# A change to a kernel

A Trainium2 kernel in Tile. Each change is traced through the code before it is run; then its result is given, and at the end why.

## The inputs

From the reference program:

~~~python
D_MODEL = 1024
BATCH = 1
SEQ = 256
DEPTH = 2
HEAD_DIM = 64
MIX_WIDTH = D_MODEL
DIFF_WIDTH = MIX_WIDTH // 2
DIFF_HEADS = DIFF_WIDTH // (2 * HEAD_DIM)
SWA_WIDTH = MIX_WIDTH - DIFF_WIDTH
SWA_Q_HEADS = SWA_WIDTH // HEAD_DIM
SWA_KV_HEADS = 2
SWA_GROUP = SWA_Q_HEADS // SWA_KV_HEADS
WINDOW = 128
BLOCK = 128
D_FF = ((8 * D_MODEL // 3 + 127) // 128) * 128
ROPE_THETA = 10000.0
ALPHA = (2.0 * DEPTH) ** 0.25
BETA = (8.0 * DEPTH) ** -0.25
LN_EPS = 1e-5
RMS_EPS = 1e-5
DQ = DIFF_HEADS * 2 * HEAD_DIM
DK = DIFF_HEADS * 2 * HEAD_DIM
DV = DIFF_HEADS * 2 * HEAD_DIM
SQ = SWA_Q_HEADS * HEAD_DIM
SK = SWA_KV_HEADS * HEAD_DIM
SV = SWA_KV_HEADS * HEAD_DIM
IN_COLS = DQ + DK + DV + SQ + SK + SV
CHUNK = 64
D_A = D_MODEL // 2
S5_H = 16
S5_G = D_A // S5_H
S5_P = 64
DT_MIN = 1e-3
DT_MAX = 1e-1
D_B = D_MODEL - D_A
POOL_WINDOWS = (2, 4, 8, 16)
POOL_GROUPS = len(POOL_WINDOWS)
POOL_C = D_B // POOL_GROUPS
SB_HEADS = 16
SB_HEAD_DIM = D_MODEL // SB_HEADS
TOP_K = 2
def setup_inputs(seed=0):
    out = dict(first_inputs(seed))
    for name, value in second_inputs(seed + 1).items():
        if name != "x":
            out[name + "_2"] = value
    return out
def setup_inputs(seed=0):
    import zlib
    import numpy as np
    out = dict(_drawn_inputs(seed))
    spreads = {}
    factors = {'swa_sink': 8.0,
     's5_lambda_re_2': 8.0,
     's5_b_im_2': 2.894,
     's5_c_re_2': 2.69,
     's5_c_im_2': 3.368,
     'ln_ffn_g_2': 3.963}
    for name, (base, spread) in spreads.items():
        noise = np.random.default_rng([zlib.crc32(name.encode()), seed]).standard_normal(out[name].shape)
        drawn = base * np.exp(spread * noise) if base else spread * noise
        out[name] = jnp.asarray(drawn.astype(out[name].dtype))
    for name, factor in factors.items():
        out[name] = (out[name] * factor).astype(out[name].dtype)
    return out
~~~

## The kernel

This version passes the check below. Parts that the changes do not touch are left out, as marked.

~~~python
import math
from contextlib import ExitStack
import concourse.bass as bass
import concourse.tile as tile
from concourse import mybir
from concourse._compat import with_exitstack
F32 = mybir.dt.float32
F32R = mybir.dt.float32r
BF16 = mybir.dt.bfloat16
I32 = mybir.dt.int32
AF = mybir.ActivationFunctionType
ALU = mybir.AluOpType
# ... lines 13 to 27 left out
class Ring:
    def __init__(self, loads):
# ... lines 30 to 34 left out
        self.done = set()
    def add_pool(self, pool, n, upto=None, tag="ring", left=None):
        self.pools.append([pool, n, [], upto, tag, left])
    def drop_pool(self, pool):
        self.pools = [q for q in self.pools if q[0] is not pool]
    def pump(self):
        while len(self.tiles) < len(self.loads):
            i = len(self.tiles)
            for q in self.pools:
                while q[2] and q[2][0] in self.done:
                    q[2].pop(0)
                if len(q[2]) < q[1] and (q[3] is None or i < q[3]) and q[5] != 0:
# ... lines 47 to 51 left out
            if q[5] is not None:
# ... lines 53 to 60 left out
    def free(self, i):
        self.done.add(i)
        self.pump()
class K:
# ... lines 65 to 85 left out
        return self.ps.tile([P, 512], F32, tag=tag, name="bank_" + tag, bufs=4)
    def evac(self, dst, src):
        self.flip ^= 1
        if self.flip:
            self.nc.scalar.copy(dst, src)
        else:
            self.nc.vector.tensor_copy(dst, src)
    def split(self, hi, lo, src):
        self.nc.scalar.copy(hi, src)
        self.nc.vector.tensor_sub(lo, src, f(hi))
    def sm(self, n, tag):
        return self.lp.tile([P, n], F32, tag="s_" + tag, name="s_" + tag, bufs=3)
    def setup(self):
        nc, I, cp = self.nc, self.I, self.cp
        C = self.consts
        ct = cp.tile([P, NC0], F32, name="consts")
        self.x = self.xp.tile([P, 2, D], F32, tag="x", name="x")
        xin = I["x"].rearrange("b (t p) d -> p (b t) d", p=P)
        nc.scalar.dma_start(ct[:, 0:P], C[:, 0:P])
        nc.sync.dma_start(self.x[:, 0], xin[:, 0])
        self.load_x1 = lambda: nc.sync.dma_start(self.x[:, 1], xin[:, 1])
        self.load_consts = lambda: nc.scalar.dma_start(ct[:, P:], C[:, P:NC0])
        o = 0
        def cut(n):
            nonlocal o
            o += n
            return ct[:, o - n:o]
        self.ident = cut(128)
        self.lowstrict = cut(128)
        self.ones = cut(128)
        self.negtri = cut(128)
        self.rotT = cut(128)
        self.inv = cut(1)
        self.mhalf = cut(8)
        self.gmask = cut(2)
        self.negones = cut(128)
        self.iota64 = cut(64)
        self.desc = cut(16)
        assert o == NC0
    def warm_up(self, n):
        if n == 2:
            self.zeros = self.sp.tile([P, 512], F32, tag="qs", name="zeros", bufs=3)
            self.nc.vector.memset(self.zeros, 0.0)
        b = self.bank()
        for i in range(n):
            self.nc.tensor.matmul(b, self.zeros[:, 0:P], self.zeros, start=(i == 0), stop=(i == n - 1))
    def half_consts(self):
        t = self.cp.tile([P, 4, P], BF16, name="hconsts")
        m = self.sp.tile([P, 4, P], F32, tag="qs", name="masks", bufs=3)
        self.nc.scalar.dma_start(m[:, 0:3], self.consts[:, NC0:NC0 + 384])
        for i in range(4):
            self.nc.gpsimd.tensor_copy(t[:, i], m[:, i] if i < 3 else self.ident)
        self.maskA, self.maskB, self.cmask, self.ident16 = (t[:, i] for i in range(4))
    def transposes_in(self, x, tt):
        nc = self.nc
        for b in range(2):
            pt = self.bank()
            for k in range(4):
                kk = 4 * b + k
                nc.tensor.transpose(pt[:, k * P:(k + 1) * P], x[:, tt, kk * P:(kk + 1) * P], self.ident)
            pv = pt.rearrange("p (k t) -> p k t", k=4)
            hi = self.xh[:, 4 * b:4 * b + 4, tt * P:(tt + 1) * P]
            lo = self.xl[:, 4 * b:4 * b + 4, tt * P:(tt + 1) * P]
            nc.scalar.copy(hi, pv)
            nc.vector.tensor_sub(lo, pv, f(hi))
    def plain_transposes_in(self, x, tt):
        for b in range(2):
            pt = self.bank()
            for k in range(4):
                kk = 4 * b + k
                self.nc.tensor.transpose(pt[:, k * P:(k + 1) * P], x[:, tt, kk * P:(kk + 1) * P], self.ident)
            self.evac(self.xT[:, 4 * b:4 * b + 4, tt * P:(tt + 1) * P], pt.rearrange("p (k t) -> p k t", k=4))
    def new_plain_xT(self, xT=None):
        self.xT = xT or self.xp.tile([P, 8, 256], F32, tag="xh", name="xT")
    def new_xT(self):
        self.xh = self.xp.tile([P, 8, 256], F32R, tag="xh", name="xh")
        self.xl = self.xp.tile([P, 8, 256], F32R, tag="xl", name="xl")
    def load_ln(self, g, b):
        t = self.lp.tile([P, 2, D], F32, tag="lnrow", name="lnrow", bufs=1)
        self.nc.gpsimd.dma_start(t[:, 0], dram(g, 0, [[0, P], [1, D]]))
# ... lines 166 to 172 stand in the diff
        if src is None:
            src = x
        else:
            alpha = 1.0
        self.mark("ln")
        turn = self.transposes_in
        if transposed == "plain":
            self.new_plain_xT(xT)
            turn = self.plain_transposes_in
        elif transposed:
            self.new_xT()
        RD = 1.0 / math.sqrt(D)
        T = [dict(s=self.sm(2, "ln"), q=self.sm(2, "lq"), m0=self.sm(1, "m0"), mu=self.sm(1, "mu"),
                  d=self.sm(1, "ld"), rs=self.sm(1, "rs")) for _ in range(2)]
        hc = [slice(0, 512), slice(512, 1024)]
        def resid(tt):
            t = T[tt]
            t["r"] = self.lp.tile([P, D], F32, tag="lnr", name="lnr", bufs=1)
            for h in range(2):
                V.scalar_tensor_tensor(t["r"][:, hc[h]], src[:, tt, hc[h]], alpha, acc[tt][h],
                                       op0=ALU.mult, op1=ALU.add, accum_out=t["s"][:, h:h + 1])
                if h == 0:
                    V.tensor_scalar(t["m0"], t["s"][:, 0:1], -RD / 512, None, op0=ALU.mult)
            V.tensor_scalar(t["mu"], t["s"][:, 0:1], t["s"][:, 1:2], -1.0 / D, op0=ALU.add, op1=ALU.mult)
        def stats(tt):
            t = T[tt]
            for h in range(2):
                jk = self.lp.tile([P, 512], BF16, tag="lnj", name="lnj", bufs=1)
                nc.scalar.activation(jk, t["r"][:, hc[h]], AF.Square, bias=t["m0"], scale=RD,
                                     accum_out=t["q"][:, h:h + 1])
            G.tensor_scalar(t["d"], t["m0"], -1.0 / RD, t["mu"], op0=ALU.mult, op1=ALU.add)
            G.tensor_tensor(t["d"], t["d"], t["d"], op=ALU.mult)
            G.tensor_scalar(t["d"], t["d"], -1.0, eps, op0=ALU.mult, op1=ALU.add)
            G.tensor_scalar(t["d"], t["d"], t["q"][:, 0:1], t["q"][:, 1:2], op0=ALU.add, op1=ALU.add)
            G.tensor_tensor(t["rs"], t["d"], self.mhalf[:, 0:1], op=ALU.pow)
            V.scalar_tensor_tensor(x[:, tt], t["r"], t["mu"], row[:, 0], op0=ALU.add, op1=ALU.mult)
        def scale(tt):
            for h in range(2):
                V.scalar_tensor_tensor(x[:, tt, hc[h]], x[:, tt, hc[h]], T[tt]["rs"], row[:, 1, hc[h]],
                                       op0=ALU.mult, op1=ALU.add)
                if store is not None:
# ... lines 214 to 230 stand in the diff
        if transposed:
            turn(x, 1)
        if done is not None:
            done(1)
    def mark(self, label):
        if self.marks is not None:
            self.marks.append((self.nc.get_next_instruction_name(), label))
    def dump(self, i):
        if self.dbg is not None:
            self.nc.gpsimd.dma_start(self.dbg[i].rearrange("(t p) d -> p t d", p=P), self.x)
    def colunit(self, parts, lo_engs=None):
        hi, lo = self.upools[self.ucount % len(self.upools)]()
        self.ucount += 1
        engs = lo_engs or (self.nc.vector,)
        for i, (sel, src) in enumerate(parts):
            self.nc.scalar.copy(sel(hi), src)
            engs[i % len(engs)].tensor_sub(sel(lo), src, f(sel(hi)))
        return hi, lo
    def unit_pool(self, pool, tags=("ch", "cl"), bufs=1):
        return lambda: tuple(pool.tile([P, 2, 8, P], F32R, tag=t, name="unit", bufs=bufs) for t in tags)
    def rowunit(self, src, lo_eng=None):
        hi = self.sp.tile([P, D], F32R, tag="rh", name="rh", bufs=2)
        lo = self.sp.tile([P, D], F32R, tag="rl", name="rl", bufs=2)
        self.nc.scalar.copy(hi, src)
        (lo_eng or self.nc.vector).tensor_sub(lo, src, f(hi))
        return hi, lo
    def S(self, out, unit, m):
        hi, lo = unit
        for k in range(8):
            a, b = hi[:, m, k, :], lo[:, m, k, :]
            self.nc.tensor.matmul(out, a, self.xh[:, k, :], start=(k == 0), stop=False)
            self.nc.tensor.matmul(out, a, self.xl[:, k, :], start=False, stop=False)
            self.nc.tensor.matmul(out, b, self.xh[:, k, :], start=False, stop=(k == 7))
    def T(self, acc, st, unit, first, last, tts=(0, 1), hs=(0, 1)):
        sh, sl = st
        hi, lo = unit
        mm = self.nc.tensor.matmul
        for tt in tts:
            a, b = sh[:, tt * P:(tt + 1) * P], sl[:, tt * P:(tt + 1) * P]
            for h in hs:
                cols = slice(512 * h, 512 * h + 512)
                mm(acc[tt][h], a, hi[:, cols], start=first, stop=False)
                mm(acc[tt][h], a, lo[:, cols], start=False, stop=False)
                mm(acc[tt][h], b, hi[:, cols], start=False, stop=last)
    def new_acc(self):
        return [[self.bank("acc") for _ in range(2)] for _ in range(2)]
    def ffn_loads(self, w_in, w_out, first=False):
        L = []
        src = lambda c0, n: w_in[:, c0:c0 + n].rearrange("(k p) c -> p k c", p=P)
        if first:
            halves = []
            def gate(t):
                halves.append(t.rearrange("p (k c) -> p k c", k=8))
                self.nc.sync.dma_start(halves[0][:, :, 0:P], src(0, P))
            def up(t):
                halves.append(t.rearrange("p (k c) -> p k c", k=8))
                self.nc.sync.dma_start(halves[1][:, :, 0:P], src(DFF, P))
                self.load_x1()
                for i in range(2):
                    self.nc.sync.dma_start(halves[i][:, :, P:2 * P], src(DFF * i + P, P))
            L += [gate, up]
        for j in range(11):
            for off in (() if first and j == 0 else (0, DFF)):
                L.append(lambda t, j=j, off=off: self.nc.sync.dma_start(
                    t.rearrange("p (k c) -> p k c", k=8),
                    w_in[:, off + 256 * j:off + 256 * j + 256].rearrange("(k p) c -> p k c", p=P)))
            L.append(lambda t, j=j: self.nc.sync.dma_start(
                t.rearrange("p (r c) -> p r c", r=2),
                w_out[256 * j:256 * j + 256, :].rearrange("(r p) c -> p r c", p=P)))
        return L
    def proj_T(self, out, unit, tt):
        hi, lo = unit
        mm = self.nc.tensor.matmul
        sl = slice(tt * P, tt * P + P)
        for b in range(2):
            ks = range(4 * b, 4 * b + 4)
            for k in ks:
                mm(out, self.xh[:, k, sl], hi[:, :, k, :], start=(k == 0), stop=False)
                mm(out, self.xh[:, k, sl], lo[:, :, k, :], start=False, stop=False)
            for k in ks:
                mm(out, self.xl[:, k, sl], hi[:, :, k, :], start=False, stop=(k == 7))
    def T_skew(self, acc, sts, units, first, last):
        n = len(units)
        for tt in range(2):
            for h in range(2):
                for j in range(n):
                    self.T(acc, sts[j], units[j], first and j == 0, last and j == n - 1, tts=(tt,), hs=(h,))
# ... lines 318 to 343 left out
        def second():
            self.pre.append(self.ffn_cols(1, (self.nc.vector, self.nc.gpsimd)))
        return first, second
    def plain_pre(self):
        def first():
            self.pre = [self.plain_unit((self.nc.vector, self.nc.gpsimd))]
        def second():
            self.pre.append(self.plain_unit((self.nc.vector, self.nc.gpsimd)))
        return first, second
    def head(self, j):
        if j == 0:
            self.hb = []
        b = self.bank()[:, :256]
        self.proj_T(b, self.pre[j], 0)
        self.hb.append(b)
    def ffn(self, row, next_pre, hooks={}):
        nc = self.nc
        self.mark("ffn")
        sp = self.sp
        acc = None
        rows = {}
        queue = []
        new_g = lambda: sp.tile([P, 2, 256], F32R, tag="rt", name="gg", bufs=3)
        new_s = lambda: sp.tile([P, 2, 256], F32, tag="qs", name="sg", bufs=3)
        def split_g(gg, cols, src):
            nc.scalar.copy(gg[:, 0, cols], src)
            nc.vector.tensor_sub(gg[:, 1, cols], src, f(gg[:, 0, cols]))
        def down(last=False):
            nonlocal acc
            i, gg = queue.pop(0)
            if acc is None:
                acc = self.new_acc()
            self.T(acc, (gg[:, 0], gg[:, 1]), rows.pop(i), i == 0, last)
            if i + 2 < NF:
                rows[i + 2] = self.ffn_rows(i + 2)
        u = list(self.pre)
        g2 = [new_g() for _ in range(2)]
        tok = {}
        def head(j, tt, fresh=False):
            if tt == 0 and not fresh:
                b = self.hb[j]
            else:
                b = self.bank()[:, :256]
                self.proj_T(b, u[j], tt)
            sg = new_s()
            s, g = sg[:, 0, :P], sg[:, 1, :P]
            nc.scalar.activation(s, b[:, 0:P], AF.Silu)
            nc.vector.tensor_mul(g, s, b[:, P:256])
            tok[j, tt] = g
        def head_tr(j, tt):
            b = self.bank()[:, :P]
            nc.tensor.transpose(b, tok.pop((j, tt)), self.ident)
            split_g(g2[j], slice(tt * P, tt * P + P), b)
        head(0, 0)
        head(1, 0)
        rows[0] = self.ffn_rows(0)
        head_tr(0, 0)
        head(0, 1)
        head_tr(1, 0)
        nxt = self.ffn_cols(2)
        head(1, 1)
        rows[1] = self.ffn_rows(1)
        head_tr(0, 1)
        queue += [(0, g2[0]), (1, g2[1])]
        for i in range(2, NF - 1):
            unit = nxt
            nxt = self.ffn_cols(i + 1)
            pg = self.bank()
            for m in range(2):
                self.S(pg[:, m * 256:m * 256 + 256], unit, m)
            if i == 2:
                head_tr(1, 1)
            sg = new_s()
            s, g = sg[:, 0], sg[:, 1]
            nc.scalar.activation(s, pg[:, 0:256], AF.Silu)
            nc.vector.tensor_mul(g, s, pg[:, 256:512])
            gg = new_g()
            split_g(gg, slice(0, 256), g)
            queue.append((i, gg))
            while len(queue) > (2 if i == 2 else 1):
# ... lines 424 to 443 stand in the diff
        nc.scalar.dma_start(pi, dram(self.I["positions"], 0, [[0, P], [1, 256]]))
        ang = wk.tile([P, 256], F32, name="ang")
        nc.vector.tensor_copy(ang, pi)
        nc.vector.tensor_scalar(ang, ang, self.inv, None, op0=ALU.mult)
        yield
        self.cos = wk.tile([P, 256], F32, name="cos")
        self.sin = wk.tile([P, 256], F32, name="sin")
        for _ in self.sincos_steps(self.sin, self.cos, ang, wk):
            yield
        self.cosq = wk.tile([P, 256], F32, name="cosq")
        self.sinq = wk.tile([P, 256], F32, name="sinq")
        nc.vector.tensor_scalar(self.cosq, self.cos, 0.125, None, op0=ALU.mult)
        nc.vector.tensor_scalar(self.sinq, self.sin, 0.125, None, op0=ALU.mult)
        while True:
            yield
    def sincos(self, sin, cos, ang, pool):
        for _ in self.sincos_steps(sin, cos, ang, pool):
            pass
    def sincos_steps(self, sin, cos, ang, pool):
        nc = self.nc
        n = sin.shape[-1]
        k = pool.tile([sin.shape[0], n], F32, tag="sck", name="sck", bufs=1)
        MAGIC = 12582912.0
        nc.vector.tensor_scalar(k, ang, 1.0 / TWO_PI, None, op0=ALU.mult)
        nc.vector.tensor_scalar(k, k, MAGIC, None, op0=ALU.add)
        nc.vector.tensor_scalar(k, k, -MAGIC, None, op0=ALU.add)
        for c in (6.28125, 0.0019350051879882812, 3.0199159819567e-07):
            nc.vector.scalar_tensor_tensor(ang, k, -c, ang, op0=ALU.mult, op1=ALU.add)
        yield
        PI = 3.1415925
        nc.vector.tensor_scalar(ang, ang, PI, -PI, op0=ALU.min, op1=ALU.max)
        nc.scalar.activation(sin, ang, AF.Sin)
        yield
        nc.vector.tensor_scalar(k, ang, math.pi / 2, TWO_PI, op0=ALU.is_gt, op1=ALU.mult)
        nc.vector.tensor_sub(k, ang, k)
        nc.vector.tensor_scalar(k, k, math.pi / 2, None, op0=ALU.add)
        nc.vector.tensor_scalar(k, k, PI, -PI, op0=ALU.min, op1=ALU.max)
        nc.scalar.activation(cos, k, AF.Sin)
    def mixer_const_loads(self):
        nc, I, cp = self.nc, self.I, self.cp
        q = nc.gpsimd.dma_start
        self.lv, self.gcol, self.sink = [], [], []
        for l in range(2):
            lv = self.wk.tile([P, 256], F32, name=f"lv{l}")
            q(lv, dram(I["diff_lambda"], l * 256, [[0, P], [1, 256]]))
            gc = cp.tile([P, 1], F32, name=f"gcol{l}")
            q(gc, dram(I["diff_subln_g"], l * 128, [[1, P], [1, 1]]))
            sk = cp.tile([P, 8], F32, name=f"sink{l}")
            q(sk, dram(I["swa_sink"], l * 8, [[0, P], [1, 8]]))
            self.lv.append(lv)
            self.gcol.append(gc)
            self.sink.append(sk)
    def mixer_consts(self):
        nc, G, cp = self.nc, self.nc.gpsimd, self.cp
        self.neglam, self.nsink = [], []
        for l in range(2):
            lv, e = self.lv[l], cp.tile([P, 2], F32, name=f"lam{l}")
            v4 = lv.rearrange("p (a b) -> p a b", a=4)
            G.tensor_mul(v4[:, 0:3:2], v4[:, 0:3:2], v4[:, 1:4:2])
            nc.vector.tensor_reduce(e, v4[:, 0:3:2], AX.X, ALU.add)
            self.neglam.append(e)
            G.tensor_scalar(self.gcol[l], self.gcol[l], 1.0 - self.lam_init(l), None, op0=ALU.mult)
            ns = cp.tile([P, 8], F32, name=f"nsink{l}")
            G.tensor_scalar(ns, self.sink[l], -1.0, None, op0=ALU.mult)
            self.nsink.append(ns)
    def lam_init(self, l):
        return 0.8 - 0.6 * math.exp(-0.3 * l)
    def mixer_lambda(self, l):
        e = self.neglam[l]
        nl = self.cp.tile([P, 1], F32, name=f"nlam{l}")
        self.nc.scalar.activation(e, e, AF.Exp)
        self.nc.gpsimd.tensor_sub(nl, e[:, 1:2], e[:, 0:1])
        self.nc.gpsimd.tensor_scalar(nl, nl, -self.lam_init(l), None, op0=ALU.add)
        self.neglam[l] = nl
    def mixer_loads(self, l):
        nc = self.nc
        w_in, w_out = self.I["w_in"][l], self.I["w_out"][l]
        L = []
        for c0 in (2048, 1536, 1792, 0, 512, 256, 768, 1024, 1280):
            L.append(lambda t, c0=c0: nc.sync.dma_start(
# ... lines 524 to 538 left out
    def plain_unit(self, lo_engs=None):
        i, W = self.ring.take()
        W = W.rearrange("p (k m c) -> p m k c", k=8, m=2)
        if lo_engs is None:
# ... lines 543 to 670 left out
    def mixer(self, l, row, next_pre):
# ... lines 672 to 774 left out
        first = lambda b, un: self.T(acc, (ys[0][:, b, :], ys[1][:, b, :]), un, b == 0, False)
# ... lines 776 to 781 left out
        acc = self.new_acc()
        first(0, r0)
        g2 = self.rows_units()
        r2 = next(g2)
# ... lines 786 to 788 left out
        r3 = next(g2)
# ... lines 790 to 835 left out
        for tt in range(2):
            for b in range(2):
                self.T(acc, y(b), units[b], False, False, tts=(tt,))
        next_pre[0]()
        g = self.rows_units()
        units = [next(g), next(g)]
        next_pre[1]()
        self.T_skew(acc, [y(2), y(3)], units, False, True)
        self.layer_norm(acc, False, row, done=self.head)
# ... lines 845 to 889 left out
    def s5_params(self, tp):
# ... lines 891 to 978 left out
        def transposed(dst, src, scale=None):
# ... lines 980 to 982 left out
            if scale is None:
# ... lines 984 to 1051 left out
    def s5_layer(self, wk, sc, projected, row, head, scanned):
# ... lines 1053 to 1108 left out
        def turn(src, i):
            n = pair(i)[0]
            bc = lambda t: t[:, n:n + 5:4, None, :].to_broadcast([P, 2, 2, P])
            p = self.sp.tile([P, 2, 2, P], F32, tag="rt", name="s5p", bufs=3)
            q = sc.tile([P, 2, 2, P], F32, tag="s5q", name="s5q", bufs=2)
            V.tensor_mul(p, src, bc(self.tc_))
            V.tensor_mul(q, src, bc(self.ts_))
            return p, q
        def turned_in(i):
            p, q = turn(xb.pop(i), i)
# ... lines 1119 to 1121 left out
        def scan(i):
# ... lines 1123 to 1127 left out
            p, q = turn(z, i)
# ... lines 1129 to 1189 left out
        acc = None
        def trow(r):
            nonlocal acc
            acc = acc or self.new_acc()
            self.T(acc, (ph[:, r], pl[:, r]), rows.pop(r), r == 0, False)
# ... lines 1195 to 1207 left out
        for i, (c, tt) in enumerate(((0, 0), (0, 1), (1, 0))):
# ... lines 1209 to 1236 left out
        head.load(self.sp, "rt", 3)
# ... lines 1238 to 1286 left out
        for q in range(2):
            self.T(acc, y(q), units[q], False, False)
        g = self.rows_units()
        units = [next(g), next(g)]
        head.pre()
        self.T_skew(acc, [y(2), y(3)], units, False, True)
        self.layer_norm(acc, False, row, "plain", done=head.done, mid=head.mid)
# ... lines 1294 to 1314 left out
    def pair_loads(self, l, pr, last=False):
        es = (2 * pr, 2 * pr + 1)
        L = [self.w13_load(l, e, n, kh) for n in ("moe_w1_2", "moe_w3_2") for kh in range(2) for e in es]
        if last:
# ... lines 1319 to 1330 left out
    def moe_loads(self, l):
        ple = self.ple_loads(l)
        L = ple[:1]
        before = {2: ple[1], 3: ple[2], 4: ple[3], 5: ple[4]}
        for pr in range(9):
# ... lines 1336 to 1340 left out
            if pr in before:
                L.append(before[pr])
        return L
    def moe_head(self, l):
        nc = self.nc
        mm = nc.tensor.matmul
        class H:
# ... lines 1348 to 1358 left out
            def proj(h, tt):
# ... lines 1360 to 1370 left out
                def rest():
                    for c, op in zip(cs, ops):
                        nc.scalar.activation(self.ple[:, tt, c], op, AF.Copy, scale=0.5)
                return rest
            def mid(h):
                return h.proj(0)
            def logits(h, tt):
                for k in range(8):
                    mm(h.rb[:, 16 * tt:16 * tt + 16], self.xT[:, k, tt * P:tt * P + P], self.rw[:, k],
                       start=(k == 0), stop=(k == 7))
            def done(h, tt):
# ... lines 1382 to 1452 left out
    def gather(self, wk, q, early=None):
# ... lines 1454 to 1457 left out
        for tt in range(2):
            nc.vector.tensor_tensor(oh[:, tt], self.iota64[:, None, :].to_broadcast([P, 4, 64]),
                                    self.pos[:, tt, es, None].to_broadcast([P, 4, 64]), op=ALU.is_equal)
        if early is None:
            early = [self.xsplit(wk, k) for k in range(XS)]
        for tt in range(2):
            nc.gpsimd.tensor_mul(og[:, tt], f(oh[:, tt]), self.gate[:, tt, es, None].to_broadcast([P, 4, 64]))
        def products():
            xg = wk.tile([P, 8, 256], F32, tag=f"xg{q % 2}", name="xg", bufs=1)
            for kp in range(4):
                b = self.bank()
                for k in (2 * kp, 2 * kp + 1):
                    xs = early[k] if k < len(early) else self.xsplit(wk, k)
# ... lines 1471 to 1496 left out
        for tt in range(2):
            ohp = f(oh[:, tt].rearrange("p e s -> p (e s)")[:, c0:c0 + 128])
            nc.tensor.transpose(tb[:, tt * P:tt * P + P], ohp, self.ident)
        for tt in range(2):
# ... lines 1501 to 1510 left out
    def pair_down(self, wk, up, get, last=False):
# ... lines 1512 to 1518 left out
        def products():
            yb = [self.bank() for _ in range(2)]
            for fh in range(2):
                by_half = last and fh == 1
# ... lines 1523 to 1543 left out
    def combine(self, acc, dn, first, last):
        yh, yl, ohT = dn
        for h in range(2):
            for tt in range(2):
                cs = slice(512 * h, 512 * h + 512)
                for i, y in enumerate((yh, yl)):
                    self.nc.tensor.matmul(acc[tt][h], ohT[:, tt * P:tt * P + P], y[:, cs],
                                          start=(first and i == 0), stop=(last and i == 1))
    def gate_unit(self):
# ... lines 1553 to 1558 left out
        for tt in range(2):
            for k in range(8):
                nc.tensor.matmul(b[:, 256 * tt:256 * tt + 256], self.xT[:, k, tt * P:tt * P + P], W[:, k],
# ... lines 1562 to 1571 left out
    def moe(self, l, wk, load_row, last=False, done=None, tail=None):
# ... lines 1573 to 1578 left out
        rest = h.proj(1)
        next(steps)
        early = [self.xsplit(wk, k, t, nc.gpsimd) for k, t in enumerate(("xs", "xs", "hs", "hs", "hT", "hT"))]
        rest()
# ... lines 1583 to 1585 left out
        ga = self.gather(wk, 0, early)()
        next(steps)
        self.mark("moe:pairs")
        acc = None
        up, dn, gn = None, None, None
        for pr in range(9):
            if pr == 6:
                row = load_row()
# ... lines 1594 to 1598 left out
            if prev is not None:
                down = self.pair_down(wk, prev, self.ring_get, pr == 8)
                if dn is not None:
# ... lines 1602 to 1604 left out
            if gn is not None:
# ... lines 1606 to 1608 left out
        self.mark("moe:end")
        self.combine(acc, dn, False, True)
        self.moe_rest(l, wk)
        if last:
            self.layer_norm(acc, False, row, transposed=False, src=self.ple, store=done)
        else:
            self.layer_norm(acc, False, row, "plain", self.ple, done, xT=self.sb_xT(wk, "xg0"))
# ... lines 1616 to 1656 left out
    def sb_head(self, tt):
# ... lines 1658 to 1663 left out
        for k in range(8):
            nc.tensor.matmul(self.v0b[:, 256 * tt:256 * tt + 256], self.xT[:, k, tt * P:tt * P + P], W[:, k],
# ... lines 1666 to 1682 left out
        self.new_xT()
        for t in range(2):
            xt, xh, xl = (a[:, :, t * P:t * P + P] for a in (self.xT, self.xh, self.xl))
            nc.scalar.copy(xh, xt)
            (nc.gpsimd, nc.vector)[t].tensor_sub(xl, xt, f(xh))
    def sb_layer(self, wk, sc, projected, row, head, scored):
# ... lines 1689 to 1767 left out
        done = [0]
        def advance(n):
            for _ in range(n):
                h = done[0]
                done[0] += 1
# ... lines 1773 to 1791 left out
        head.load(wk, "pp", 2)
# ... lines 1793 to 1795 left out
        acc = self.new_acc()
        y = lambda q: (yh[:, q, :], yl[:, q, :])
        for u in range(3):
            g = self.rows_units()
            for q in (2 * u, 2 * u + 1):
                self.T(acc, y(q), next(g), q == 0, False)
# ... lines 1802 to 1805 left out
        head.pre()
        self.T_skew(acc, [y(6), y(7)], units, False, True)
        self.layer_norm(acc, False, row, "plain", done=head.done, mid=head.mid)
NX = (3, 3)
XS = 4
def build(ctx, tc, I, consts, out, dbg=None, stop=None, start=0):
# ... lines 1812 to 1846 left out
    with ExitStack() as c1:
# ... lines 1848 to 1850 left out
        with ExitStack() as cr, ExitStack() as c2:
# ... lines 1852 to 1854 left out
            k.new_xT()
            if start == 0:
# ... lines 1857 to 1861 left out
                k.head(0)
                k.transposes_in(k.x, 1)
                k.head(1)
# ... lines 1865 to 1870 left out
            if start == 0:
                first = {}
                def early():
                    k.load_consts()
                    k.half_consts()
                    first["row"] = rows(0, 0)
# ... lines 1877 to 1879 left out
                hooks = {2: early, 4: step, 5: step, 6: step, 7: step, 8: step, 9: k.mixer_consts}
                for l in range(2):
                    k.ffn((lambda: first["row"]) if l == 0 else rows(l, 0), k.mixer_pre(), hooks if l == 0 else {})
# ... lines 1883 to 1888 left out
        if start <= 1:
# ... lines 1890 to 1892 left out
            with ExitStack() as c3:
# ... lines 1894 to 1899 left out
                else:
# ... lines 1901 to 1904 left out
                    for j in range(2):
                        k.head(j)
# ... lines 1907 to 1915 left out
    def moe(l, last):
        with ExitStack() as c1:
            wk = k.pool(c1, "mo")
            k.upools = [A]
            if start == 2 + 2 * l:
# ... lines 1921 to 1924 left out
                h.mid()()
                k.new_plain_xT()
                for tt in range(2):
                    k.plain_transposes_in(k.x, tt)
                    h.done(tt)
# ... lines 1930 to 1934 left out
            def store(tt, cs):
                nc.sync.dma_start(out[0, tt * P:tt * P + P, cs], k.x[:, tt, cs])
            k.moe(l, wk, lambda: k.load_ln(I["ln_ffn_g_2"][l], I["ln_ffn_b_2"][l]), last, store if last else k.sb_head)
# ... lines 1938 to 1944 left out
    if start <= 3:
        with ExitStack() as c1:
# ... lines 1947 to 1955 left out
            if start == 3:
                k.new_plain_xT(k.sb_xT(wk, "sbxT"))
                k.ucount = 0
                for tt in range(2):
                    k.plain_transposes_in(k.x, tt)
# ... lines 1961 to 1965 left out
def make_consts():
# ... lines 1967 to 1983 left out
    g2 = (i // 16) % 2
    gmask = np.stack([g2 == 0, g2 == 1], axis=1) * 1.0
# ... lines 1986 to 1993 left out
    return np.ascontiguousarray(np.concatenate(
        [ident, lowstrict, ones, negtri, R.T, inv, mhalf, gmask, -ones, iota64, desc, maskA, maskB, cmask] + pool,
# ... lines 1996 to 2029 left out
~~~

## The check

Each version is built for the chip and then run in the instruction-level simulator with its race detector on. The run must end, and the outputs must be finite and agree with the reference within bounds. A version can fail by a data race, a semaphore race, a deadlock, NaN or inf, wrong values, a read of memory that it has not written, or a refusal by the build. The simulator fills memory that was never written with NaN and refuses most reads of bytes that still belong to an earlier tile. Tile gives a tile its slot at its first write; tiles of one tag take their slots in the order in which the code first writes them, while other ready work may be reordered; a deadlock over slots is found when the kernel is built.

## Change 1, to the kernel above

~~~diff
--- before.py
+++ after.py
@@ -166,7 +166,7 @@
         self.nc.gpsimd.dma_start(t[:, 1], dram(b, 0, [[0, P], [1, D]]))
         return t
     def layer_norm(self, acc, half, row, transposed=True, src=None, done=None, mid=None, xT=None,
-                   store=None, early=False):
+                   store=None, over=None):
         nc, x = self.nc, self.x
         V, G = nc.vector, nc.gpsimd
         alpha, eps = (2 * ALPHA, 4 * EPS) if half else (ALPHA, EPS)
@@ -214,17 +214,23 @@
                     store(tt, hc[h])
         resid(0)
         stats(0)
-        if early:
+        if over is None:
+            rest = mid() if mid is not None else None
+            resid(1)
             scale(0)
-        rest = mid() if mid is not None else None
-        resid(1)
-        if not early:
+            stats(1)
+            if rest is not None:
+                rest()
+            if transposed:
+                turn(x, 0)
+        else:
+            over[0]()
             scale(0)
-        stats(1)
-        if rest is not None:
-            rest()
-        if transposed:
+            over[1]()
             turn(x, 0)
+            over[2]()
+            resid(1)
+            stats(1)
         if done is not None:
             done(0)
         scale(1)
@@ -424,20 +430,24 @@
                 down()
             if i in hooks:
                 hooks[i]()
-        next_pre[0]()
         u[0] = nxt
         g2[0] = new_g()
         _, gg = queue.pop()
         before, last = rows.pop(NF - 2), rows.pop(NF - 1)
-        part = lambda g, r, tt, h, end: self.T(acc, (g[:, 0], g[:, 1]), r, False, end, (tt,), (h,))
-        for tt in range(2):
-            head(0, tt, fresh=True)
-            part(gg, before, tt, 0, False)
-            head_tr(0, tt)
-            part(gg, before, tt, 1, False)
+        def part(g, r, tt, end):
             for h in range(2):
-                part(g2[0], last, tt, h, True)
-        self.layer_norm(acc, True, row() if callable(row) else row, done=self.head, mid=next_pre[1], early=True)
+                self.T(acc, (g[:, 0], g[:, 1]), r, False, end, (tt,), (h,))
+                if h == 0 and not end:
+                    head_tr(0, tt)
+        def over0():
+            head(0, 1, fresh=True)
+            part(gg, before, 1, False)
+        head(0, 0, fresh=True)
+        part(gg, before, 0, False)
+        next_pre[0]()
+        part(g2[0], last, 0, True)
+        self.layer_norm(acc, True, row() if callable(row) else row, done=self.head,
+                        over=(over0, next_pre[1], lambda: part(g2[0], last, 1, True)))
     def rope_tables(self):
         nc, wk = self.nc, self.wk
         pi = wk.tile([P, 256], I32, name="posi")
~~~

### Trace

1. The diff, hunk by hunk.
 - Signature: `early=False` becomes `over=None`.
 - Body of `layer_norm`: the `over is None` branch covers calls without `over`. The `else` branch runs `over[0]`, `scale(0)`, `over[1]`, `turn(x, 0)`, `over[2]`, `resid(1)`, `stats(1)`. It touches `x`, the `T` statistics, `lnr` (one slot), the PSUM `acc` banks and `xh`/`xl`.
 - Tail of `ffn`: `next_pre[0]()` moves later. `part` now loops over `h` and calls `head_tr` itself. The token-half-1 work `head(0, 1, fresh=True)`, `part(gg, before, 1, False)` and `part(g2[0], last, 1, True)` moves into callbacks run inside `layer_norm`. It touches ring tiles, `rt` and `qs` tiles, rotating banks and the four `acc` banks.

2. The `over is None` branch first. Calls without `early` formerly ran `mid`, `resid(1)`, `scale(0)`, `stats(1)`, `rest`, `turn`. The new branch issues the same sequence. The only printed call with `early=True` was the one in `ffn`, and it now passes `over`. Other printed calls (`self.layer_norm(acc, False, row, done=self.head)`, `self.layer_norm(acc, False, row, "plain", done=head.done, mid=head.mid)`, and the `store` and `xT` ones) carry no `early`, so their behaviour is unchanged.

3. The rewritten `part`. For `part(gg, before, 0, False)`: h=0 runs `T` on `acc[0][0]` with `gg`, then `head_tr(0, 0)` pops `tok[0, 0]` (set by `head(0, 0, fresh=True)`), then h=1 runs on `acc[0][1]`. For `part(g2[0], last, 0, True)`: `not end` is false, so there is no second transpose, and it reads `g2[0]` columns 0:128, which `split_g(g2[j], slice(tt * P, tt * P + P), b)` wrote. The six matmuls per tt have `first=False`, and `stop` falls only on the last. The order of sums in each bank matches the old code, so nothing is lost for token half 0.

4. PSUM groups across the callbacks. `resid(0)` reads `acc[0][0]` and `acc[0][1]`, whose last matmuls precede `layer_norm`. Matmuls for `acc[1][h]` are issued inside `over0` and `over[2]`, and `resid(1)` comes after `over[2]`. Each `acc` tile is its own [P, 512] F32 bank, 2 KiB, so a read of `acc[0]` and a write of `acc[1]` lie in different banks, and the Trainium skill's PSUM page confines collisions to one bank and quadrant. This order is sound.

5. Single-slot tiles. `lnr` has `bufs=1`: `t["r"]` for tt=0 is last read by the `scalar_tensor_tensor` that ends `stats(0)`, and the second `lnr` is first written in `resid(1)`. All readers of the first precede that in the code, so its release does not depend on the second. `lnj` is written and dropped within `stats`. No cycle shows here.

6. `over[1]` is `next_pre[1]`, and its return value is now ignored. The printed `second` functions only do `self.pre.append(...)` and return None, so no `rest` callback is lost in those. The body of `mixer_pre` is left out apart from what is printed around it, so its ring order cannot be traced in full.

7. What does `head(0, 1, fresh=True)` read when it runs inside `over0`? In `head`, with tt=1, the branch is `self.proj_T(b, u[j], tt)`. `proj_T` reads `self.xh[:, k, sl]` and `self.xl[:, k, sl]`, with `sl = slice(128, 256)`, for k = 0..7. These are attributes looked up at the call, not captured when `ffn` began.

8. Which tile is `self.xh` at that point? The `layer_norm` call in `ffn` passes no `transposed`, so it takes the default `transposed=True`. Near its top stands
 `elif transposed: self.new_xT()`,
 and `new_xT` does `self.xh = self.xp.tile([P, 8, 256], F32R, tag="xh", name="xh")` and the same for `xl`. That happens before `resid(0)`, so before `over[0]()`. In the old code both `head(0, tt, fresh=True)` calls came before `self.layer_norm(...)` and read the previous pair, filled by the layer's input transposes. Now tt=0 still reads the old pair, while tt=1 reads the new one.

9. Is anything written to the new pair before that read? The writers are in `transposes_in`: `nc.scalar.copy(hi, pv)` and `nc.vector.tensor_sub(lo, pv, f(hi))`, with columns `tt * P:(tt + 1) * P`. In the new branch `turn(x, 0)` follows `over[1]()` and fills columns 0:128. Columns 128:256 are filled by `turn(x, 1)`, after `done(0)` and `scale(1)`. At the time of `over0` no instruction has written any byte of either tile. The first matmul, `mm(out, self.xh[:, 0, 128:256], hi[:, :, 0, :], start=True...)`, therefore reads a tile without a first write, hence without a slot of its own.

10. Can scheduling rescue it? The read precedes the write in the code, so no read-after-write dependency on `turn(x, 1)` is recorded. Making that write come first would also be circular: `x[:, 1]` after normalisation needs `resid(1)`, which needs `acc[1]`, which needs this head. So no order gives the read its proper data. Even if the bytes happened to be the old pair's slot, they would be bytes of another tile.

11. Other ends, briefly. The `over[2]` lambda uses `g2[0]` and `last`, both bound earlier and not rebound. `done(0)` calls `self.head(0)`, whose `proj_T` for tt=0 reads columns 0:128 of the new pair after `turn(x, 0)`, which is right. Moving `next_pre[0]()` past `part(gg, before, 0, False)` changes only when its units are taken; the ring lines are partly left out.

12. Weighing. The fault in steps 7 to 9 is certain in each `ffn` pass that is built, beginning with the first layer. It is met as a PSUM matmul reading never-written `xh` columns 128:256, before any output could carry NaN. A builder refusal or a slot deadlock from a tile read before its first write is conceivable, but no printed line shows it. NaN or wrong values would only be the consequence. The forecast is a failure by a read of memory never written or belonging to an earlier tile.

Verdict before the run: it reads memory that it has not written, or goes out of bounds (chance of passing: 3 in 100).

### Result

The version read memory that it had not written, or went out of bounds.

~~~text
RuntimeError: Attempt to read data for sbuf tensor xh_1968 (id: 206) accessed memory that's potentially conflicting with
  - xh_105 (line 161, id: 13)
~~~

## Trying a fix

Steps 8 and 9 found this: `xh_1968` is the new pair that `over0` reads unwritten. `xh_105`, made at line 161 in `new_xT`, is an earlier tile on those bytes. The repair must keep `self.xh` and `self.xl` on the filled pair until `over[0]()` has been issued.

~~~diff
--- before.py
+++ after.py
@@ -180,5 +180,5 @@
             self.new_plain_xT(xT)
             turn = self.plain_transposes_in
-        elif transposed:
+        elif transposed and over is None:
             self.new_xT()
         RD = 1.0 / math.sqrt(D)
@@ -226,4 +226,5 @@
         else:
             over[0]()
+            self.new_xT()
             scale(0)
             over[1]()
~~~

`head(0, 1, fresh=True)` now reads the filled pair, and `turn(x, 0)` writes the new one after that last read in code order. `over[2]` reads only `g2[0]` and `last`, so no later callback printed here needs the old pair. No tile or byte is added. The remaining risk is the left-out ring, row-unit and mixer unit code, where the moved `next_pre[0]()` and the longer-lived `last` could hide a slot cycle. Chance of passing: 88 in 100.

The patched version passed the check.

In the patched code the filled pair stays bound through `over[0]()`, and the passing run bears out that the early rebinding was the fault; the patched version was not run on a chip. The word "must" before the patch is too strict: handing the old pair to the projection in `over0` would also keep its reads on the filled tiles. The patch cures the fault and keeps the whole change. It gives up generality: the `else` branch calls `self.new_xT()` whatever `transposed` is, and a "plain" call with `over` would still rebind `self.xT` early. The printed call in `ffn` uses the default.

## Why change 1 failed

The deciding rule, that most reads of bytes that still belong to an earlier tile are refused, is the checker's, shown by the message; the late lookup is in the code. Which instruction read is not named; likely the first matmul of that projection.

Harm on a chip is not shown: if the new tile shares the slot of the pair bound before, the read could find the very values that this projection wants.

The trace in hindsight. The forecast was right, and by the real cause. Steps 7 to 9 decided it, and they hold. Step 3 miscounts: six matmuls fall on each bank, so twelve on each token half, and `stop` falls on the last of each bank; this did not bear on the outcome. Step 10's claim that no order gives the read its proper data is not proved, since the old pair's bytes are the ones the projection needs. Step 10 left open whether the bytes would be the old pair's; the message shows a conflict with an earlier `xh` tile, but not that it was the pair bound just before. Step 12's doubt about a builder refusal or slot deadlock is settled: the simulator reported the read. Step 6 and the last remark of step 11 rested partly on left-out lines; the patched version passed with the moved `next_pre[0]()` and the ignored return value in place.

To carry over. When a change moves work into callbacks run inside another function, check each attribute that the callback looks up at the call, here `self.xh` and `self.xl`, against every rebinding that the function makes before invoking it.
